# A change to a kernel

A Trainium2 kernel in raw Bass. Each change is traced through the code before it is run; then its result is given, and at the end why.

## The inputs

From the reference program:

~~~python
D_MODEL = 1024
BATCH = 1
SEQ = 512
DEPTH = 2
DEC_BATCH = 8
DEC_SEQ = 1
PAST_LEN = 2048
PAGE_SIZE = 128
N_A = DEPTH // 2
N_B = DEPTH - N_A
MIX_W = D_MODEL
MEM_W = D_MODEL // 4
TOK_W = MIX_W - MEM_W
H_A = 6
DH_A = TOK_W // H_A
H_B = 6
DV_B = TOK_W // H_B
DQK_B = DV_B // 2
H_M = 4
DH_M = MEM_W // H_M
N_MEM = 256
CHUNK = 128
Q_BLOCK = 128
N_GROUPS = 4
EXP_PER_GROUP = 4
N_EXPERTS = N_GROUPS * EXP_PER_GROUP
TOP_K_IN_GROUP = 2
D_EXPERT = D_MODEL // 4
ALPHA = (2.0 * DEPTH) ** 0.25
BETA = (8.0 * DEPTH) ** -0.25
LN_EPS = 1e-5
F32 = jnp.float32
A_SPLITS = (TOK_W, TOK_W, TOK_W, TOK_W, H_A, H_A, MEM_W)
B_SPLITS = (2 * H_B * DQK_B, MEM_W)
KV_SPLITS = (2 * H_B * DQK_B, H_B * DV_B)
A_IN = sum(A_SPLITS)
B_IN = sum(B_SPLITS)
KV_W = sum(KV_SPLITS)
kernel_name = 'yoco_mlstm_diffattn_hmoe_step'
~~~

The reference program's inputs, by name, type and shape:

~~~text
x_prompt: float32 [1, 512, 1024]
x_sample: float32 [8, 1, 1024]
mem_prompt: float32 [1, 256, 1024]
cache_mem_k: float32 [2, 8, 256, 4, 64]
cache_mem_v: float32 [2, 8, 256, 4, 64]
state_mlstm_C: float32 [1, 8, 6, 128, 128]
state_mlstm_n: float32 [1, 8, 6, 128]
state_mlstm_m: float32 [1, 8, 6]
cache_k: float32 [160, 128, 2, 6, 64]
cache_v: float32 [160, 128, 6, 128]
page_table: int32 [8, 16]
w_in_a: float32 [1, 1024, 3340]
b_igate: float32 [1, 6]
b_fgate: float32 [1, 6]
w_in_b: float32 [1, 1024, 1024]
lambda_qk: float32 [1, 4, 64]
subln_g: float32 [1, 128]
w_kv_shared: float32 [1024, 1536]
w_mem_kv: float32 [2, 1024, 512]
w_out: float32 [2, 1024, 1024]
ln_mix_g: float32 [2, 1024]
ln_mix_b: float32 [2, 1024]
ln_ffn_g: float32 [2, 1024]
ln_ffn_b: float32 [2, 1024]
w_group: float32 [2, 1024, 4]
b_group: float32 [2, 4]
w_router: float32 [2, 1024, 16]
b_router: float32 [2, 16]
w_e1: float32 [2, 16, 1024, 256]
w_e3: float32 [2, 16, 1024, 256]
w_e2: float32 [2, 16, 256, 1024]
~~~

## The kernel

This version passes the check below. Parts that the changes do not touch are left out, as marked.

~~~python
from contextlib import ExitStack
import numpy as np
import concourse.bass as bass
import concourse.mybir as mybir
F32 = mybir.dt.float32
I32 = mybir.dt.int32
U32 = mybir.dt.uint32
ALU = mybir.AluOpType
ACT = mybir.ActivationFunctionType
AX = mybir.AxisListType
P = 128
D = 1024
KC = D // P
SEQ = 512
NB = 8
TOK = SEQ + NB
HALF = TOK // 2
PT = SEQ // P
NT = PT + 1
H = 6
HM = 4
DM = 64
NMEM = 256
MT = NMEM // P
TOKW = 768
QSCALE = float(P) ** -0.5
# ... lines 27 to 92 left out
    def link(self, eng, ins):
        self.n += 1
        ins.then_inc(self.sem, 1)
        eng.wait_ge(self.sem, self.n)
def build(nc, I, O, stop=None):
    ctx = ExitStack()
    with ctx:
# ... lines 100 to 109 left out
        XT = sb("XT", [P, KC, TOK])
        CAT = sb("CAT", [P, KC, TOK])
        MEMKT = sb("MEMKT", [P, 2, MT, NMEM])
        MEMV = sb("MEMV", [P, 2, MT, NMEM])
        MQ = sb("MQ", [P, MT, TOK])
# ... lines 115 to 128 left out
        out_done = sem("out_done")
# ... lines 130 to 133 left out
        stores = [0]
        def store(eng, dst, src):
            stores[0] += 1
            eng.dma_start(dst, src).then_inc(out_done, 16)
# ... lines 138 to 140 left out
            for u in units:
                u["n"] = units_done[0]
                units_done[0] += 1
                evac[u["by"]] += 1
                u["emptied"] = evac[u["by"]]
            return units
        def bank_of(u):
            return PB[u["n"] % 4]
        def quarter_outs(width, dsts, funcs):
            return [(lambda b, j=j: b[32 * j:32 * j + NB, 0:width // 4], dsts[j], funcs[j]) for j in range(4)]
        def natural_unit(slab_n, t, outs, by, col=0, width=512, src=XT):
            r = rows(t)
            return dict(slab=slab_n, m=r, w=width, by=by, quarters=t == PT,
                        lhsT=lambda w, k: src[:, k, t * P:t * P + r],
                        rhs=lambda w, k: w[:, k, col:col + width], outs=outs)
        XS = nc.dram_tensor("XS", (ROWS, D), F32, kind="Internal").ap()
        YS = nc.dram_tensor("YS", (ROWS, D), F32, kind="Internal").ap()
        lent = []
        def sem_a(name):
            lent.append(nc.alloc_semaphore(name))
            return lent[-1]
        WHR = 6
        wh_in = [sem_a(f"wh_in{i}") for i in range(WHR)]
        x_in = [sem_a("x_in0"), sem_a("x_in1")]
        wg_in, consts_in, small_in, mem_in, rest_in = (sem_a(n) for n in ("wg_in", "consts_in", "small_in", "mem_in", "rest_in"))
        xs_zero, mk_done, mk_evac = sem_a("xs_zero"), sem_a("mk_done"), sem_a("mk_evac")
# ... lines 167 to 172 stand in the diff
        state_in = [sem_a("state_in0"), sem_a("state_in1")]
        state_out = [sem_a("state_out0"), sem_a("state_out1")]
        vs_out, vb_in, cb_new = sem_a("vs_out"), sem_a("vb_in"), sem_a("cb_new")
        norm_in, prod_ready, qc_ready, sm_out, ns_ready = (sem_a(n) for n in ("norm_in", "prod_ready", "qc_ready", "sm_out", "ns_ready"))
        WH = at("WH", 0, [P, WHR, KC, 256])
        QK = at("QK", 49152, [P, 2 * H, TOK])
        V1 = at("V1", 74112, [P, NT, H, P + 1])
        SO = at("SO", 89600, [P, NT, TOKW])
        MEMT = at("MEMT", 104960, [P, KC, NMEM])
        DEC = at("DEC", 113152, [P, 1280])
        IG = at("IG", 118272, [H, TOK])
        FG = at("FG", 120352, [H, TOK])
        GC = at("GC", 122432, [H, SEQ])
        ROWM = at("ROWM", 124480, [H, SEQ])
        SRC = at("SRC", 126528, [H, SEQ])
        ROWA = at("ROWA", 128576, [H, TOK])
        DG = at("DG", 130656, [H, 3 * H * NB + H])
        COLS = at("COLS", 131264, [P, 2, PT, H])
        WS = at("WS", 131456, [P, PT, H])
        SBC = at("SBC", 131552, [P, 3, H, NB])
        SR = at("SR", 132128, [H, 3, NB])
        SLM = at("SLM", 132224, [H, 2, NB])
        DEN = at("DEN", 132288, [P, 2, PT])
        PR = at("PR", 132320, [P, 2, NB])
        WG = at("WG", 132384, [P, KC, 2 * H])
        SMP = at("SMP", 132768, [P, H, 5, NB])
        MB = at("MB", 133728, [P, SEQ])
        cat_all = CAT[:, :, :].rearrange("p k n -> p (k n)")
        ZERO = cat_all[:, 4 * TOK:4 * TOK + D]
        MKN = cat_all[:, H * TOK:H * TOK + 4 * NMEM].rearrange("p (l t n) -> p l t n", l=2, t=MT)[:, 0]
# ... lines 203 to 205 left out
        CB = xspare[:, 1536:3584].rearrange("p (s b d) -> p s b d", s=2, b=NB)
        VB = xspare[:, 3584:4608].rearrange("p (b d) -> p b d", b=NB)
        SW = xspare[:, 4608:4608 + 8 * H * NB].rearrange("p (s h b) -> p s h b", s=8, h=H)
# ... lines 209 to 243 left out
        def sample_unit(n, dsts, func, bank):
            return [dict(slab=n, m=NB, w=256, by="act", bank=bank, quarters=True,
                         lhsT=lambda w, k: XT[:, k, SEQ:TOK], rhs=lambda w, k: w[:, k, :],
# ... lines 247 to 251 left out
        def mem_units(c, banks):
            dst = (MKN, MEMV[:, 0, :, :])[c]
# ... lines 254 to 275 left out
        for u in order:
            u["prev"] = on_bank.get(u["bank"])
# ... lines 278 to 289 left out
        with nc.Block() as block:
            @block.sync
            def _(sp):
# ... lines 293 to 297 left out
                def state(h):
                    if h >= 2:
                        sp.wait_ge(state_out[h % 2], 16 * (h // 2))
                    sp.dma_start(CB[:, h % 2, :, :], I["C"][:, :, h, :].rearrange("b p d -> p b d")).then_inc(state_in[h % 2], 16)
                def state_back(h):
                    sp.wait_ge(cb_new, h + 1)
                    sp.dma_start(O["C_s"][:, :, h, :].rearrange("b p d -> p b d"), CB[:, h % 2, :, :]).then_inc(state_out[h % 2], 16)
                def maxima(h):
                    sp.dma_start(MB[:, :], MROWS[h:h + 1, :].broadcast_to([P, SEQ])).then_inc(mb_in, 16)
# ... lines 307 to 310 left out
                def values(h):
                    if h > 0:
                        sp.wait_ge(cb_new, h)
                    sp.dma_start(VB[:, :, :].rearrange("p b d -> p (b d)"), VROWS[h:h + 1, :].broadcast_to([P, NB * P])).then_inc(vb_in, 16)
# ... lines 315 to 321 left out
                sp.dma_start(SW[:, 0, :, :], I["nT"]).then_inc(norm_in, 16)
# ... lines 323 to 328 left out
                maxima(0)
                weights(4)
                weights(5)
                values_back(0)
                values(0)
                sp.dma_start(MEMT[:, :, :], I["memT"]).then_inc(mem_in, 16)
                sp.dma_start(WR[:, :, :, :], I["w_r"]).then_inc(rest_in, 16)
                sp.dma_start(PG[:, :], I["pages"]).then_inc(rest_in, 16)
                sp.wait_ge(gates_d, 1)
                store(sp, O["m_p"], ROWA[:, SEQ - 1:SEQ])
                store(sp, O["m_s"], SLM[:, 1, :])
                for h in range(H):
                    if h + 1 < H:
                        sp.wait_ge(e_ready, h + 1)
                        maxima(h + 1)
                    if h > 0:
                        state_back(h - 1)
                        values(h)
                    for n in (WHR + 2 * h, WHR + 2 * h + 1):
                        if n < NWH:
                            weights(n)
                    if 0 < h and h + 1 < H:
                        state(h + 1)
                    if h in (1, 3):
                        values_back((h + 1) // 2)
                sp.wait_ge(ns_ready, H)
# ... lines 355 to 369 stand in the diff
                    for u in units:
                        if u["prev"] is not None:
                            pe.wait_ge(*emptied(u["prev"]))
                        if u.get("gates"):
                            pe.wait_ge(wg_in, 16)
                            for k in range(KC):
                                if k % 4 == 0:
                                    pe.wait_ge(x_in[k // 4], 16)
                                for j in range(4):
                                    last = nc.tensor.matmul(PB[u["bank"]][32 * j:32 * j + H, 0:HALF], WG[:, k, H * (j // 2):H * (j // 2) + H],
                                                            XT[:, k, (j % 2) * HALF:(j % 2 + 1) * HALF], start=(k == 0), stop=(k == KC - 1))
                            last.then_inc(proj_done, 1)
                            continue
                        n = u["slab"]
                        pe.wait_ge(wh_in[n % WHR], 16 * (n // WHR + 1))
                        w = wh(n)
                        for k in range(KC):
                            if u.get("quarters"):
                                for j in range(4):
                                    last = nc.tensor.matmul(PB[u["bank"]][32 * j:32 * j + NB, 0:64], u["lhsT"](w, k), u["rhs"](w, k)[:, j * 64:(j + 1) * 64],
                                                            start=(k == 0), stop=(k == KC - 1))
                                continue
                            last = nc.tensor.matmul(PB[u["bank"]][:, 0:u["w"]], u["lhsT"](w, k), u["rhs"](w, k),
                                                    start=(k == 0), stop=(k == KC - 1))
                        last.then_inc(proj_done, 1)
                def turned_keys():
                    for t in range(MT):
                        pe.wait_ge(*emptied(after_num[5][t]))
                    for a in range(MT):
                        for t in range(MT):
                            last = nc.tensor.transpose(PB[4][:, (a * MT + t) * P:(a * MT + t + 1) * P], MKN[:, t, a * P:(a + 1) * P], ident)
# ... lines 401 to 414 left out
                for h in range(H):
# ... lines 416 to 427 left out
                    else:
                        pe.wait_ge(sm_out, h)
# ... lines 430 to 458 left out
                    for b in range(NB):
                        last = nc.tensor.matmul(SMALLS[:, 4 * NB + b:4 * NB + b + 1], CB[:, h % 2, b, :],
# ... lines 461 to 469 left out
            def _(act):
# ... lines 471 to 500 left out
                for h in range(H):
# ... lines 502 to 509 left out
                    nc.scalar.activation(CN[:, h, :], PB[7][:, 0:P + 1], ACT.Copy, scale=QSCALE).then_inc(cn_out, 1)
# ... lines 511 to 517 left out
                    nc.scalar.activation(CAT[:, h, 0:SEQ], PB[6][:, :], ACT.Copy).then_inc(tokt_out, 1)
# ... lines 519 to 521 left out
            def _(dve):
                def link(ins):
                    dve_chain.link(dve, ins)
                ttt, tsc, stt = nc.vector.tensor_tensor, nc.vector.tensor_scalar, nc.vector.scalar_tensor_tensor
# ... lines 526 to 541 left out
                link(stt(FG[:, :], FG[:, :], 0.0, ROWA[:, :], ALU.min, ALU.subtract))
                link(nc.vector.tensor_tensor_scan(GC[:, :], FG[:, 0:SEQ], SRC[:, :], 0.0, ALU.add, ALU.add))
                link(ttt(SRC[:, :], IG[:, 0:SEQ], GC[:, :], ALU.subtract))
# ... lines 545 to 547 left out
                ttt(ROWA[:, 0:SEQ], GC[:, :], ROWM[:, :], ALU.add).then_inc(gates_c, 1)
                empty(first_v[1:2])
                link(ttt(SLM[:, 0, :], FG[:, SEQ:TOK], SMALL[0:H, 2:2 + NB], ALU.add))
                link(ttt(SLM[:, 1, :], SLM[:, 0, :], IG[:, SEQ:TOK], ALU.max))
                ttt(SR[:, 0, :], SLM[:, 0, :], SLM[:, 1, :], ALU.subtract)
                ttt(SR[:, 1, :], IG[:, SEQ:TOK], SLM[:, 1, :], ALU.subtract).then_inc(gates_c, 1)
# ... lines 554 to 556 left out
                for q in range(3):
                    ttt(DG[:, q * H * NB:(q + 1) * H * NB].rearrange("p (h b) -> p h b", h=H),
                        SR[:, q:q + 1, :].broadcast_to([H, H, NB]),
                        const("ident", 0, H, 0, H).unsqueeze(2).broadcast_to([H, H, NB]), ALU.mult)
# ... lines 561 to 563 left out
                nc.vector.tensor_copy(SBC[:, :, :, :].rearrange("p q h b -> p (q h b)"), PB[7][:, 64:64 + 3 * H * NB])
                link(nc.vector.tensor_copy(COLS[:, :, :, :].rearrange("p q j h -> p (q j h)"), PB[7][:, 0:2 * PT * H]))
                ttt(WS[:, :, :], COLS[:, 0, :, :], PB[7][:, 64 + 3 * H * NB:64 + 3 * H * NB + H].unsqueeze(1).broadcast_to([P, PT, H]),
# ... lines 567 to 569 left out
                prev, new, floor = SBC[:, 0, :, :], SBC[:, 1, :, :], SBC[:, 2, :, :]
                nT, n_new, kd, qk, den, rden, unused, acc = (SW[:, i, :, :] for i in range(8))
# ... lines 572 to 576 left out
                def products(h):
# ... lines 578 to 580 left out
                    q8, k8 = QK[:, h, SEQ:TOK], QK[:, H + h, SEQ:TOK]
                    if h > 0:
                        dve.wait_ge(qc_ready, h)
                    ttt(PR[:, 0, :], q8, k8, ALU.mult)
                    ttt(PR[:, 1, :], q8, nT[:, h, :], ALU.mult).then_inc(prod_ready, 1)
                    stt(kd[:, h, :], k8, QSCALE, new[:, h, :], ALU.mult, ALU.mult)
                    link(ttt(n_new[:, h, :], prev[:, h, :], nT[:, h, :], ALU.mult))
                    ttt(n_new[:, h, :], n_new[:, h, :], kd[:, h, :], ALU.add).then_inc(ns_ready, 1)
                    dve.wait_ge(ns_ready, h + 1)
                def update(h):
                    new_c = CB[:, h % 2, :, :]
                    link(ttt(new_c, new_c, prev[:, h, :].unsqueeze(2).broadcast_to([P, NB, P]), ALU.mult))
                    dve.wait_ge(vb_in, 16 * (h + 1))
                    link(ttt(VB[:, :, :], VB[:, :, :], kd[:, h, :].unsqueeze(2).broadcast_to([P, NB, P]), ALU.mult))
                    ttt(new_c, new_c, VB[:, :, :], ALU.add).then_inc(cb_new, 1)
                exponents(0)
                for h in range(H):
                    dve.wait_ge(exp_done, h + 1)
                    for j in range(PT):
                        last = ttt(decay(j)[:, 0:P], decay(j)[:, 0:P], const("upper"), ALU.mult)
                    link(last)
                    dve.wait_ge(qk_ready, h + 1)
                    for j in range(PT):
                        last = stt(decay(j), qk_bank(j), QSCALE, decay(j), ALU.mult, ALU.mult)
                    last.then_inc(p_ready, 1)
                    products(h)
                    if h > 0:
                        update(h - 1)
                    empty(before_num[h])
                    dve.wait_ge(num_ready, h + 1)
                    nc.vector.tensor_copy(DEN[:, 0, 0:3], PB[4][:, P:P + 2 * (P + 1) + 1:P + 1])
                    link(nc.vector.tensor_copy(DEN[:, 0, 3:4], PB[5][:, P:P + 1]))
                    link(stt(DEN[:, 0, :], DEN[:, 0, :], -1.0, DEN[:, 0, :], ALU.mult, ALU.max))
                    link(ttt(DEN[:, 0, :], DEN[:, 0, :], COLS[:, 1, :, h], ALU.max))
                    link(nc.vector.reciprocal(DEN[:, 1, :], DEN[:, 0, :]))
                    for u in before_num[2 * (h // 2)]:
                        dve.wait_ge(*emptied(u))
                    for i in range(PT):
                        last = stt(SO[:, i, h * P:(h + 1) * P], num_of(i)[:, 0:P], DEN[:, 1, i:i + 1], SO[:, i, h * P:(h + 1) * P],
                                   ALU.mult, ALU.mult)
                    last.then_inc(tok_ready, 1)
                    if h + 1 < H:
                        exponents(h + 1)
# ... lines 624 to 642 stand in the diff
                pool.wait_ge(wh_in[1], 16)
                for g in range(ROWS // P):
                    pool.dma_start(XS[g * P:(g + 1) * P, :], ZERO).then_inc(xs_zero, 16)
                for g in range(NG, ROWS // P):
                    pool.dma_start(YS[g * P:(g + 1) * P, :], ZERO).then_inc(xs_zero, 16)
                pool.wait_ge(xs_zero, 16 * (2 * (ROWS // P) - NG))
        xres_in = sem("xres_in")
        ms_ready, ms_max, ms_exp, ms_norm = sem("ms_ready"), sem("ms_max"), sem("ms_exp"), sem("ms_norm")
        mt_ready, mt_out, mo_ready, mo_out = sem("mt_ready"), sem("mt_out"), sem("mo_ready"), sem("mo_out")
        cm_in, qm_ready = sem("cm_in"), sem("qm_ready")
        ss_ready, ss_max, ss_exp = sem("ss_ready"), sem("ss_max"), sem("ss_exp")
        st2_ready, st2_out, so_ready, so_diag, sf_ready = (
            sem(n) for n in ("st2_ready", "st2_out", "so_ready", "so_diag", "sf_ready"))
        def memory_attention(l):
            with ExitStack() as st:
                PM = sb(f"PM{l}", [P, 2, PT, NMEM], c=st)
                PMT = sb(f"PMT{l}", [P, 2, MT, SEQ], c=st)
                MX = sb(f"MX{l}", [P, 2, 3, PT], c=st)
                QM = sb(f"QM{l}", [P, MT, NB, 32], c=st)
                CMK = sb(f"CMK{l}", [P, NB, MT, NMEM], c=st)
                CMV = sb(f"CMV{l}", [P, NB, MT, NMEM], c=st)
                PSM = sb(f"PSM{l}", [P, 2, NMEM], c=st)
                PST = sb(f"PST{l}", [P, 2, MT * P], c=st)
                OM = sb(f"OM{l}", [P, 2, NMEM], c=st)
                SX = sb(f"SX{l}", [P, 2, 4], c=st)
                b4, b2 = HM * l, 2 * l
                def score_bank(hh, t):
# ... lines 670 to 681 stand in the diff
                            sp.dma_start(X[0:NB, PT, :], I["xs"]).then_inc(xres_in, 16)
                    @block.tensor
                    def _(pe):
                        def scores(hh):
                            if hh >= 2:
                                pe.wait_ge(ms_exp, b4 + hh - 1)
                            for t in range(PT):
                                last = nc.tensor.matmul(score_bank(hh, t), MQ[head_rows(hh), hh // 2, t * P:(t + 1) * P],
                                                        MEMKT[head_rows(hh), l, hh // 2, :], start=True, stop=True)
                            last.then_inc(ms_ready, 1)
                        def sample_scores():
                            pe.wait_ge(cm_in, 32 * (l + 1))
                            pe.wait_ge(qm_ready, l + 1)
                            pe.wait_ge(ms_exp, b4 + HM)
                            for g in range(2):
                                for a in range(MT):
                                    for j in range(4):
                                        last = nc.tensor.matmul(PB[2 * g][32 * j:32 * j + 32, 0:NMEM], QM[:, a, 4 * g + j, :],
                                                                CMK[:, 4 * g + j, a, :], start=(a == 0), stop=(a == MT - 1))
                                last.then_inc(ss_ready, 1)
                        scores(0)
                        scores(1)
                        for hh in range(HM):
                            pe.wait_ge(ms_norm, b4 + hh + 1)
                            if hh > 0:
                                pe.wait_ge(mt_out, 2 * (b4 + hh))
# ... lines 708 to 719 left out
                            for m in range(MT):
                                last = nc.tensor.matmul(PB[6 + hh % 2][head_rows(hh), :], MEMV[:, l, m, hh * DM:(hh + 1) * DM],
# ... lines 722 to 730 left out
                            pe.wait_ge(st2_out, b2 + g + 1)
                            for m in range(MT):
                                for j in range(4):
                                    last = nc.tensor.matmul(PB[6 + g][32 * j:32 * j + 32, 0:NMEM],
                                                            PST[:, g, m * P + 32 * j:m * P + 32 * j + 32], CMV[:, 4 * g + j, m, :],
                                                            start=(m == 0), stop=(m == MT - 1))
                            last.then_inc(so_ready, 1)
                        for g in range(2):
                            pe.wait_ge(so_diag, b2 + g + 1)
                            for a in range(MT):
                                last = nc.tensor.matmul(PB[1 + 2 * g][:, a * 4:a * 4 + 4], OM[:, g, a * P:(a + 1) * P],
                                                        const("group_of"), start=True, stop=True)
                            last.then_inc(sf_ready, 1)
                    @block.scalar
                    def _(act):
                        def exponentials(hh):
                            act.wait_ge(ms_max, b4 + hh + 1)
                            for t in range(PT):
                                last = nc.scalar.activation(PM[:, hh % 2, t, :], score_bank(hh, t), ACT.Exp, scale=SSCALE,
                                                            bias=MX[:, hh % 2, 0, t:t + 1], accum_out=MX[:, hh % 2, 1, t:t + 1])
                            last.then_inc(ms_exp, 1)
                        exponentials(0)
                        for hh in range(HM):
                            if hh + 1 < HM:
                                exponentials(hh + 1)
# ... lines 756 to 761 stand in the diff
                            act.wait_ge(ss_max, b2 + g + 1)
                            nc.scalar.activation(PSM[:, g, :], PB[2 * g][:, 0:NMEM], ACT.Exp, scale=SSCALE, bias=SX[:, g, 0:1],
                                                 accum_out=SX[:, g, 1:2]).then_inc(ss_exp, 1)
                    @block.vector
                    def _(dve):
                        def link(ins):
                            dve_chain.link(dve, ins)
                        link(nc.vector.memset(QM[:, :, :, :], 0.0))
# ... lines 770 to 775 stand in the diff
                                dve.wait_ge(ms_norm, b4 + hh - 1)
                            for c in range(2):
                                last = nc.vector.tensor_reduce(MX[:, hh % 2, 2, 2 * c:2 * c + 2],
                                                               PB[2 * (hh % 2) + c][:, :].rearrange("p (t n) -> p t n", t=2),
                                                               AX.X, ALU.max)
                            link(last)
                            nc.vector.tensor_scalar(MX[:, hh % 2, 0, :], MX[:, hh % 2, 2, :], -SSCALE, None, ALU.mult).then_inc(ms_max, 1)
                        maximum(0)
                        maximum(1)
                        for hh in range(HM):
                            dve.wait_ge(ms_exp, b4 + hh + 1)
                            link(nc.vector.reciprocal(MX[:, hh % 2, 2, :], MX[:, hh % 2, 1, :]))
# ... lines 788 to 793 stand in the diff
                                maximum(hh + 2)
                        for g in range(2):
                            dve.wait_ge(ss_ready, b2 + g + 1)
                            link(nc.vector.tensor_reduce(SX[:, g, 2:3], PB[2 * g][:, 0:NMEM], AX.X, ALU.max))
                            nc.vector.tensor_scalar(SX[:, g, 0:1], SX[:, g, 2:3], -SSCALE, None, ALU.mult).then_inc(ss_max, 1)
                        for g in range(2):
                            dve.wait_ge(st2_ready, b2 + g + 1)
                            nc.vector.tensor_copy(PST[:, g, :], PB[4 + g][:, 0:MT * P]).then_inc(st2_out, 1)
                        for g in range(2):
                            link(nc.vector.reciprocal(SX[:, g, 3:4], SX[:, g, 1:2]))
                            dve.wait_ge(so_ready, b2 + g + 1)
                            nc.vector.scalar_tensor_tensor(OM[:, g, :], PB[6 + g][:, 0:NMEM], SX[:, g, 3:4], const("memdiag"),
                                                           ALU.mult, ALU.mult).then_inc(so_diag, 1)
                        for g in range(2):
                            dve.wait_ge(sf_ready, b2 + g + 1)
                            nc.vector.tensor_copy(CAT[:, H:H + MT, SEQ + 4 * g:SEQ + 4 * g + 4],
                                                  PB[1 + 2 * g][:, 0:8].rearrange("p (a b) -> p a b", a=MT))
        half_in = [sem(f"half_in{i}") for i in range(4)]
        wv_in = [sem(f"wv_in{c}") for c in range(3)]
        kv_out = sem("kv_out")
        ln_in, mm_ready, mm_used, var_ready, sd_ready, xn_ready = (
            sem(n) for n in ("ln_in", "mm_ready", "mm_used", "var_ready", "sd_ready", "xn_ready"))
        xt_ready, xt_out, lgt_ready, lgt_out, lg_ready = (
            sem(n) for n in ("xt_ready", "xt_out", "lgt_ready", "lgt_out", "lg_ready"))
        norms = [0]
        def norm_steps(nc, dve, t, n, LNS, GB):
# ... lines 820 to 829 left out
            dve_chain.link(dve, nc.vector.reciprocal(st[:, 15:16], st[:, 14:15]))
# ... lines 831 to 860 left out
        cat_flat = CAT[:, :, :].rearrange("p k n -> p (k n)")
# ... lines 862 to 884 left out
        def output_and_norm(l):
            with ExitStack() as st:
                GB = at(f"GBM{l}", 122880, [P, 2, D])
                LNS = at(f"LNSM{l}", 131072, [P, 2, 20])
                LT = at(f"LT{l}", 131232, [20, TOK])
# ... lines 890 to 894 left out
                with nc.Block() as block:
                    @block.sync
                    def _(sp):
                        for c, name in enumerate(("ln_mix_g", "ln_mix_b")):
                            sp.dma_start(GB[:, c, :], I[name][l:l + 1, :].broadcast_to([P, D])).then_inc(ln_in, 16)
# ... lines 900 to 912 left out
                    def _(pe):
                        pe.wait_ge(wout_in, 32 * (l + 1))
                        for i in range(NT + 1):
                            if i < NT:
# ... lines 917 to 919 left out
                                for c in range(2):
                                    for k in range(KC):
                                        if t < PT:
                                            last = nc.tensor.matmul(PB[2 * (i % 2) + c][:, :], CAT[:, k, t * P:(t + 1) * P],
                                                                    w_out(c)[:, k, :], start=(k == 0), stop=(k == KC - 1))
                                            continue
                                        for j in range(4):
                                            last = nc.tensor.matmul(PB[2 * (i % 2) + c][32 * j:32 * j + NB, 0:P], CAT[:, k, SEQ:TOK],
# ... lines 928 to 954 left out
                    def _(act):
                        for i, t in enumerate(ORDER):
                            deviation_step(nc, act, t, n0 + i, LNS)
                            if i == NT - 1:
                                act.wait_ge(lgt_ready, 2 * l + 1)
                                nc.scalar.activation(LT[:, 0:(PT - 1) * P], PB[2][0:20, 0:(PT - 1) * P], ACT.Copy)
                                nc.scalar.activation(LT[:, SEQ:TOK], PB[2][0:20, 3 * P:3 * P + NB], ACT.Copy).then_inc(lgt_out, 1)
# ... lines 962 to 986 left out
        def route(l, R):
# ... lines 988 to 992 left out
            with nc.Block() as block:
                @block.sync
                def _(sp):
                    if l == 0:
                        sp.wait_ge(mem1_out, 4)
                        sp.dma_start(O["mem_k"][1].rearrange("(t p) d -> p t d", p=P), MKN1).then_inc(mem1_kept, 16)
                        sp.dma_start(O["mem_v"][1].rearrange("(t p) d -> p t d", p=P), MEMV[:, 1, :, :]).then_inc(mem1_kept, 16)
# ... lines 1000 to 1014 left out
                    nc.tensor.matmul(PB[3][:, 0:NT * NE], const("before"), MS[:, 2, :, :].rearrange("p t e -> p (t e)"),
                                     start=True, stop=False)
# ... lines 1017 to 1028 left out
                def _(act):
# ... lines 1030 to 1033 left out
                    if l == 0:
                        for n in range(4):
                            c, t = divmod(n, MT)
                            act.wait_ge(mem1_ready, n + 1)
                            nc.scalar.activation((MKN1, MEMV[:, 1, :, :])[c][:, t, :], PB[(0, 1, 5, 6)[n]][:, 0:256], ACT.Copy).then_inc(mem1_out, 1)
# ... lines 1039 to 1048 left out
                def _(dve):
                    def link(ins):
                        dve_chain.link(dve, ins)
                    tt, ts, stt, red = nc.vector.tensor_tensor, nc.vector.tensor_scalar, nc.vector.scalar_tensor_tensor, nc.vector.tensor_reduce
                    def pick(out, x, m, tmp, first):
# ... lines 1054 to 1056 left out
                        link(tt(fours(tmp), fours(x), m.unsqueeze(2).broadcast_to(shape), ALU.is_equal))
                        link(stt(tmp, tmp, -99.0, const("iota4")[:, 0:4 * m.shape[1]], ALU.mult, ALU.add))
                        link(red(first, fours(tmp), AX.X, ALU.min))
                        link(tt(fours(out), fours(tmp), first.unsqueeze(2).broadcast_to(shape), ALU.is_equal))
# ... lines 1061 to 1073 left out
                    link(stt(by_tile(x4), by_tile(one)[:, :, 4:20], -1e30, LG[:, :, 4:20], ALU.mult, ALU.add))
                    pick(two, x4, low, O4[:, 2, :], M4[:, 1, :])
                    for q, hot in enumerate((by_tile(one)[:, :, 4:20], by_tile(two))):
                        last = tt(MS[:, q, :, :].rearrange("p t (g k) -> p t g k", g=4), hot.rearrange("p t (g k) -> p t g k", g=4),
                                  GHV[:, :, :].unsqueeze(3).broadcast_to([P, NT, 4, 4]), ALU.mult)
# ... lines 1079 to 1090 left out
                    link(stt(KEY[:, 0, :], count[:, FIXED:NE], float(NE), const("iotaov")[:, FIXED:NE], ALU.mult, ALU.subtract))
                    link(tt(SORT[:, 0, :, :], KEY[:, 0, :].unsqueeze(1).broadcast_to(square), KEY[:, 0, :].unsqueeze(2).broadcast_to(square), ALU.is_gt))
                    link(red(KEY[:, 1, :], SORT[:, 0, :, :], AX.X, ALU.add))
                    link(tt(OH[:, :, :], KEY[:, 1, :].unsqueeze(2).broadcast_to(square), const("iotaov")[:, 0:NR].unsqueeze(1).broadcast_to(square), ALU.is_equal))
                    link(tt(SORT[:, :, :, :], OH[:, :, :].unsqueeze(1).broadcast_to([P, 2, NR, NR]),
                            places[:, :, FIXED:NE].unsqueeze(2).broadcast_to([P, 2, NR, NR]), ALU.mult))
# ... lines 1097 to 1101 left out
                    link(tt(past, start.unsqueeze(2).broadcast_to([P, NE, 7]),
                            const("past").unsqueeze(1).broadcast_to([P, NE, 7]), ALU.is_gt))
# ... lines 1104 to 1107 left out
                    link(stt(zero, first_row, -float(ROWS0), cap, ALU.add, ALU.add))
                    link(stt(start, start, float(OVR), zero, ALU.mult, ALU.subtract))
                    every = [P, NT, NE]
                    dve.wait_ge(rk_ready, 2 * l + 2)
                    link(tt(RK[:, 0, :, :], rk, cap.unsqueeze(1).broadcast_to(every), ALU.is_ge))
                    link(tt(RK[:, 0, :, :], RK[:, 0, :, :], start.unsqueeze(1).broadcast_to(every), ALU.mult))
                    link(tt(RK[:, 0, :, :], rk, RK[:, 0, :, :], ALU.add))
                    link(tt(RK[:, 0, :, :], RK[:, 0, :, :], first_row.unsqueeze(1).broadcast_to(every), ALU.add))
# ... lines 1116 to 1120 left out
                    tt(T4[:, 0, :, :], LG[:, :, 0:4], by_tile(top)[:, :, 0:1].broadcast_to([P, NT, 4]), ALU.subtract).then_inc(rt_exp, 1)
# ... lines 1122 to 1124 left out
                    link(tt(SORT[:, 0, :, :], OH[:, :, :].rearrange("p e q -> p q e"), const("iotaov")[:, FIXED:NE].unsqueeze(1).broadcast_to(square), ALU.mult))
# ... lines 1126 to 1129 left out
                    link(tt(of, upto.unsqueeze(1).broadcast_to([P, OVER, NE]), const("iotaov").unsqueeze(2).broadcast_to([P, OVER, NE]), ALU.is_le))
# ... lines 1131 to 1135 left out
                    link(nc.vector.reciprocal(SW2[:, 3, :], SW2[:, 3, :]))
                    dve.wait_ge(rt_done, 2 * l + 2)
                    link(ts(SW2[:, 1, :], SW2[:, 0, :], 1.0, None, ALU.add))
                    link(nc.vector.reciprocal(SW2[:, 1, :], SW2[:, 1, :]))
# ... lines 1140 to 1347 left out
        def combination(l, R):
# ... lines 1349 to 1354 left out
            def on_sp(sp):
                sp.wait_ge(y_all, l + 1)
                for c, name in enumerate(("ln_ffn_g", "ln_ffn_b")):
                    sp.dma_start(GB[:, c, :], I[name][l:l + 1, :].broadcast_to([P, D])).then_inc(ln_in, 16)
# ... lines 1359 to 1399 left out
            def on_dve(dve, first_tile=None):
                stt = nc.vector.scalar_tensor_tensor
                def residual(i):
# ... lines 1403 to 1410 left out
                    dve_chain.link(dve, stt(x, x, ALPHA, y0, ALU.mult, ALU.add))
                    stt(x, y1, WT2[0:r, 1, t:t + 1], x, ALU.mult, ALU.add, accum_out=st[:, 0:1]).then_inc(sum_done, 1)
                    dve.wait_ge(sum_done, NT * l + i + 1)
                    nc.vector.tensor_scalar(st[:, 2:3], st[:, 0:1], -1.0 / D, None, ALU.mult).then_inc(var_ready, 1)
                def normed(i):
# ... lines 1416 to 1419 left out
                    dve_chain.link(dve, nc.vector.reciprocal(st[:, 15:16], st[:, 14:15]))
                    dve_chain.link(dve, stt(x, x, st[:, 2:3], GB[0:r, 0, :], ALU.add, ALU.mult))
                    stt(x, x, st[:, 15:16], GB[0:r, 1, :], ALU.mult, ALU.add).then_inc(xn_ready, 1)
# ... lines 1423 to 1464 left out
        Q12 = at("Q12", 81920, [P, H, TOK])
        K12 = at("K12", 94400, [P, H, TOK])
# ... lines 1467 to 1494 left out
        PP = CAT[:, :, :].rearrange("p k n -> p (k n)")[:, 0:2 * PAST].rearrange("p (g q n) -> p g q n", g=2, q=PAGES)
# ... lines 1496 to 1507 left out
        for c in range(3):
            units.append(dict(slab=c, place=Q_AT[c], m=NB, w=256, by="act", quarters=True,
                              lhsT=lambda w, k: XT[:, k, SEQ:TOK], rhs=lambda w, k: w[:, k, :],
# ... lines 1511 to 1513 left out
        units.append(dict(by="dve", outs=[(lambda b, f=f, q=q: b[DM * q:DM * q + DM, NB * f:NB * f + NB],
                                           QD[DM * q:DM * q + DM, f, :, 2 * f + q], ACT.Copy) for f in range(H) for q in range(2)]))
# ... lines 1516 to 1553 left out
        for hh in range(HM):
# ... lines 1555 to 1570 left out
        before, now, at_stream, at_softmax, last_at = [], 0.0, 0, 0, 0.0
# ... lines 1572 to 1661 left out
        with nc.Block() as block:
# ... lines 1663 to 1711 left out
            def _(pool):
# ... lines 1713 to 1715 left out
                pool.dma_start(O["k12"], K12[:, :, :]).then_inc(kv_out, 16)
                pool.dma_start(O["v"][0:SEQ, :].rearrange("(t p) d -> p t d", p=P), VN[:, 0:PT, :]).then_inc(kv_out, 16)
                pool.dma_start(O["v"][SEQ:TOK, :], VN[0:NB, PT, :]).then_inc(kv_out, 16)
                pool.wait_ge(kv_out, 48)
            @block.tensor
            def _(pe):
# ... lines 1722 to 1922 left out
                for k, (kind, n) in enumerate(items):
# ... lines 1924 to 1974 left out
                    elif kind == "memv":
                        pe.wait_ge(mt_out, 2 * (HM + n + 1))
                        for m in range(MT):
                            last = nc.tensor.matmul(PB[2 * (n % 2)][head_rows(n), :], MEMV[:, 1, m, n * DM:(n + 1) * DM],
# ... lines 1979 to 1982 left out
            def _(act):
# ... lines 1984 to 2049 left out
                for k, (kind, n) in enumerate(items):
# ... lines 2051 to 2077 left out
                    elif kind == "post":
                        act.wait_ge(ot_ready, n + 1)
                        nc.scalar.activation(CAT[:, n, 0:SEQ], post_bank(n)[:, :], ACT.Copy, scale=SMALL[:, 10:11]).then_inc(ot_out, 1)
# ... lines 2081 to 2085 left out
                    elif kind == "memv":
                        act.wait_ge(mo_ready, HM + n + 1)
                        nc.scalar.activation(CAT[head_rows(n), H + n // 2, 0:SEQ], PB[2 * (n % 2)][head_rows(n), :], ACT.Copy).then_inc(mo_out, 1)
                samples(len(items))
            @block.vector
            def _(dve):
                def link(ins):
                    dve_chain.link(dve, ins)
# ... lines 2094 to 2104 left out
                def samples(k):
                    for kind, *a in before[k]:
# ... lines 2107 to 2129 left out
                        elif kind == "cmv":
                            g = a[0]
                            link(nc.vector.reciprocal(SX[:, g, 3:4], SX[:, g, 1:2]))
# ... lines 2133 to 2135 left out
                        elif kind == "cmf":
                            g = a[0]
                            dve.wait_ge(sf_ready, 3 + g)
                            nc.vector.tensor_copy(CAT[:, H:H + MT, SEQ + 4 * g:SEQ + 4 * g + 4],
                                                  PB[6 + g][:, 0:8].rearrange("p (a b) -> p a b", a=MT)).then_inc(cf_done, 1)
                        elif kind == "vown":
# ... lines 2142 to 2144 left out
                            link(nc.vector.reciprocal(SD[:, g, 13:14], SD[:, g, 12:13]))
# ... lines 2146 to 2158 left out
                        elif kind == "sq":
                            nc.vector.tensor_tensor(OS[:, 1, :, :], OS[:, 0, :, :], OS[:, 0, :, :], ALU.mult).then_inc(sq_ready, 1)
                            dve.wait_ge(sq_sd, 1)
                            link(nc.vector.reciprocal(OS[:, 3, :, :], OS[:, 2, :, :]))
                            link(nc.vector.tensor_tensor(OS[:, 0, :, :], OS[:, 0, :, :], OS[:, 3, :, :], ALU.mult))
                            link(nc.vector.tensor_scalar(CAT[:, 0:H, SEQ:TOK], OS[:, 0, :, :], SMALL[:, 10:11], 1.0 - LAM_INIT, ALU.mult, ALU.mult))
# ... lines 2165 to 2182 left out
                def scaled(h):
                    nc.vector.scalar_tensor_tensor(tokens_of(h), tokens_of(h), 1.0 - LAM_INIT,
                                                   SS[:, 2, h, :].unsqueeze(2).broadcast_to([P, PT, P]), ALU.mult, ALU.mult).then_inc(on_ready, 1)
# ... lines 2186 to 2195 left out
                def mem_normalise(hh):
                    dve.wait_ge(ms_exp, HM + hh + 1)
                    link(nc.vector.reciprocal(MX[:, hh % 2, 2, :], MX[:, hh % 2, 1, :]))
# ... lines 2199 to 2218 left out
                for k, (kind, n) in enumerate(items):
                    if kind != "weights":
                        samples(k)
                    if kind == "unit":
                        unit(n)
                        if n == K_ALL - 1:
                            dve.wait_ge(proj_act, act_by(K_ALL))
                            dve.wait_ge(proj_dve, dve_by(K_ALL))
                            nc.vector.tensor_copy(KNEW[:, :, :], K12[:, :, SEQ:TOK]).then_inc(qd_ready, 1)
                        if n == nu - 1:
                            dve.wait_ge(proj_act, act_by(nu))
                            dve.wait_ge(proj_dve, dve_by(nu))
                            for hh in range(HM):
                                last = nc.vector.tensor_copy(QM[head_rows(hh), hh // 2, :, hh], MQ[head_rows(hh), hh // 2, SEQ:TOK])
# ... lines 2233 to 2236 left out
                    elif kind == "weights":
                        h, i = turns[n]
                        dve.wait_ge(de_ready, n + 1)
                        link(nc.vector.reciprocal(MD[:, n % 2, 2, :], MD[:, n % 2, 1, :]))
# ... lines 2241 to 2247 left out
                    elif kind == "values":
                        if n == 17:
                            dve.wait_ge(rms_sd, 1)
                            link(nc.vector.reciprocal(SS[:, 2, 0:POSTS, :], SS[:, 1, 0:POSTS, :]))
                        if n - 17 in range(POSTS):
                            scaled(n - 17)
                        if n == len(turns) - 1:
                            dve.wait_ge(rms_sd, 2)
                            link(nc.vector.reciprocal(SS[:, 2, POSTS:H, :], SS[:, 1, POSTS:H, :]))
# ... lines 2257 to 2274 left out
        with nc.Block() as block:
            @block.sync
            def _(sp):
# ... lines 2278 to 2280 left out
                for i, t in enumerate(ORDER):
                    sp.wait_ge(xn_ready, combine1["first"] + i + 1)
                    store(sp, O["y"][t * P:t * P + rows(t), :], X[0:rows(t), t, :])
                sp.wait_ge(out_done, 16 * stores[0])
# ... lines 2285 to 2301 left out
OUTS = {
    "y": (TOK, D), "k12": (P, H, TOK), "v": (TOK, TOKW),
    "C_s": (NB, P, H, P), "CN_p": (P, H, P + 1), "m_p": (H, 1), "m_s": (H, NB), "n_s": (P, H, NB),
    "mem_k": (2, NMEM, 256), "mem_v": (2, NMEM, 256),
# ... lines 2306 to 2346 left out
def prepare(nc, inputs, stop=None):
    arrays, I, O = {}, {}, {}
    for name, a in lay_out(inputs).items():
        arrays["in_" + name] = a
        I[name] = nc.dram_tensor("in_" + name, a.shape, mybir.dt.from_np(a.dtype), kind="ExternalInput").ap()
    for name, shape in OUTS.items():
        O[name] = nc.dram_tensor("out_" + name, shape, F32, kind="ExternalOutput").ap()
    build(nc, I, O, stop)
    return arrays
def kernel(**inputs):
# ... lines 2357 to 2363 left out
    k = o["k12"].transpose(2, 1, 0).reshape(TOK, 2, H, DM)
    return tuple(np.ascontiguousarray(a) for a in (
        y[:SEQ].reshape(1, SEQ, D), y[SEQ:].reshape(NB, 1, D),
        o["mem_k"].reshape(2, 1, NMEM, HM, DM), o["mem_v"].reshape(2, 1, NMEM, HM, DM),
        o["CN_p"][:, :, :P].transpose(1, 0, 2)[None, None], o["CN_p"][:, :, P].T[None, None], o["m_p"][:, 0][None, None],
        k[:SEQ][None], v[:SEQ].reshape(1, SEQ, H, P),
        o["C_s"].transpose(0, 2, 1, 3)[None], o["n_s"].transpose(2, 1, 0)[None], o["m_s"].T[None],
        k[SEQ:].reshape(NB, 1, 2, H, DM), v[SEQ:].reshape(NB, 1, H, P)))
~~~

## The check

Each version is built for the chip and then run in the instruction-level simulator with its race detector on. The run must end, and the outputs must be finite and agree with the reference within bounds. A version can fail by a data race, a semaphore race, a deadlock, NaN or inf, wrong values, a read of memory that it has not written, or a refusal by the build. The simulator fills memory that was never written with NaN and refuses most reads of bytes that still belong to an earlier tile. The race detector takes semaphore waits and drains, with what follows from them, as order. Queue order serves between TensorE's matmuls and transposes, except in the row-tile case below; on another engine it does not order a compute instruction's write after an earlier compute instruction's read, whatever the distance. It also counts as data races, when nothing orders them, two engines on one PSUM bank and 32-partition quadrant, reads included; two matmuls from different row tiles of one tiling mode into one bank and quadrant; and two Pool instructions in which different Q7 cores both read or both write the same 16 partitions, the cores being counted from each operand's start partition. A wait on an engine's compute instruction covers its earlier compute instructions. Most reads of SBUF or PSUM bytes last written under another tensor's name are refused, padding included.

## Change 1, to the kernel above

~~~diff
--- before.py
+++ after.py
@@ -167,6 +167,7 @@
         gates_a, gates_b, gates_c, gates_d = sem_a("gates_a"), sem_a("gates_b"), sem_a("gates_c"), sem_a("gates_d")
         cols_ready, cols_out, ws_arg, ws_ready = sem_a("cols_ready"), sem_a("cols_out"), sem_a("ws_arg"), sem_a("ws_ready")
         row_out, mb_in, e_ready, exp_done = sem_a("row_out"), sem_a("mb_in"), sem_a("e_ready"), sem_a("exp_done")
+        smp_done = sem_a("smp_done")
         qk_ready, p_ready, num_ready, tok_ready = sem_a("qk_ready"), sem_a("p_ready"), sem_a("num_ready"), sem_a("tok_ready")
         tokt_ready, tokt_out = sem_a("tokt_ready"), sem_a("tokt_out")
         kt_ready, kw_ready, cn_ready, cn_out = sem_a("kt_ready"), sem_a("kw_ready"), sem_a("cn_ready"), sem_a("cn_out")
@@ -355,15 +356,11 @@
                 store(sp, O["n_s"], SW[:, 1, :, :])
                 sp.wait_ge(cn_out, H)
                 store(sp, O["CN_p"], CN[:, :, :])
-                state_back(H - 1)
                 sp.wait_ge(proj_act, evac["act"])
                 sp.wait_ge(proj_dve, evac["dve"])
                 store(sp, O["mem_k"][0].rearrange("(t p) d -> p t d", p=P), MKN)
-                store(sp, O["mem_v"][0].rearrange("(t p) d -> p t d", p=P), MEMV[:, 0, :, :])
                 for c in range(2):
                     sp.dma_start(WOUT0[:, c, :, :], I["w_out"][0][:, :, c * 512:(c + 1) * 512]).then_inc(wout_in, 16)
-                sp.wait_ge(out_done, 16 * stores[0])
-                sp.wait_ge(rest_in, 32)
             @block.tensor
             def _(pe):
                 def project(units):
@@ -624,19 +621,6 @@
                     empty(after_num[h])
                     dve.wait_ge(qc_ready, h + 1)
                     nc.vector.tensor_copy(SMP[:, h, :, :].rearrange("p a b -> p (a b)"), SMALLS).then_inc(sm_out, 1)
-                update(H - 1)
-                dve.wait_ge(sm_out, H)
-                link(stt(qk, SMP[:, :, 0, :], QSCALE, new, ALU.mult, ALU.mult))
-                link(ttt(den, SMP[:, :, 1, :], prev, ALU.mult))
-                link(ttt(den, den, qk, ALU.add))
-                link(stt(den, den, -1.0, den, ALU.mult, ALU.max))
-                link(ttt(den, den, floor, ALU.max))
-                link(nc.vector.reciprocal(rden, den))
-                link(ttt(rden, rden, SMP[:, :, 3, :], ALU.mult))
-                link(ttt(qk, qk, SMP[:, :, 2, :], ALU.mult))
-                link(ttt(acc, SMP[:, :, 4, :], prev, ALU.mult))
-                link(ttt(acc, acc, qk, ALU.add))
-                ttt(CAT[:, 0:H, SEQ:TOK], acc, rden, ALU.mult)
             @block.gpsimd
             def _(pool):
                 pool_chain.link(pool, nc.gpsimd.memset(ZERO, 0.0))
@@ -670,12 +654,19 @@
                     return PB[2 * (hh % 2) + t // 2][:, (t % 2) * NMEM:(t % 2 + 1) * NMEM]
                 def head_rows(hh):
                     return slice(DM * (hh % 2), DM * (hh % 2) + DM)
+                stored_keys = stores[0]
                 with nc.Block() as block:
                     @block.sync
                     def _(sp):
+                        store(sp, O["mem_v"][0].rearrange("(t p) d -> p t d", p=P), MEMV[:, 0, :, :])
                         sp.dma_start(CMK[:, :, :, :], I["cmK"][l]).then_inc(cm_in, 16)
                         sp.dma_start(CMV[:, :, :, :], I["cmV"][l]).then_inc(cm_in, 16)
                         if l == 0:
+                            sp.wait_ge(cb_new, H)
+                            sp.dma_start(O["C_s"][:, :, H - 1, :].rearrange("b p d -> p b d"), CB[:, (H - 1) % 2, :, :]).then_inc(state_out[(H - 1) % 2], 16)
+                            sp.wait_ge(out_done, 16 * stores[0])
+                            sp.wait_ge(rest_in, 32)
+                            sp.wait_ge(smp_done, 1)
                             sp.wait_ge(state_out[0], 48)
                             sp.wait_ge(state_out[1], 48)
                             sp.dma_start(X[:, 0:PT, :], I["x"].rearrange("(t p) d -> p t d", p=P)).then_inc(xres_in, 16)
@@ -756,6 +747,8 @@
                             act.wait_ge(mt_ready, b4 + hh + 1)
                             nc.scalar.activation(PMT[:, hh % 2, 1, :], PB[5][:, :], ACT.Copy).then_inc(mt_out, 1)
                             act.wait_ge(mo_ready, b4 + hh + 1)
+                            if hh == 0:
+                                act.wait_ge(out_done, 16 * stored_keys)
                             nc.scalar.activation(CAT[head_rows(hh), H + hh // 2, 0:SEQ], PB[6 + hh % 2][head_rows(hh), :],
                                                  ACT.Copy).then_inc(mo_out, 1)
                         for g in range(2):
@@ -770,6 +763,29 @@
                         for hh in range(HM):
                             last = nc.vector.tensor_copy(QM[head_rows(hh), hh // 2, :, hh], MQ[head_rows(hh), hh // 2, SEQ:TOK])
                         last.then_inc(qm_ready, 1)
+                        ttt, stt = nc.vector.tensor_tensor, nc.vector.scalar_tensor_tensor
+                        prev, new, floor = SBC[:, 0, :, :], SBC[:, 1, :, :], SBC[:, 2, :, :]
+                        n_new, kd, qk, den, rden, unused, acc = (SW[:, i, :, :] for i in range(1, 8))
+                        def last_state():
+                            h = H - 1
+                            new_c = CB[:, h % 2, :, :]
+                            link(ttt(new_c, new_c, prev[:, h, :].unsqueeze(2).broadcast_to([P, NB, P]), ALU.mult))
+                            dve.wait_ge(vb_in, 16 * (h + 1))
+                            link(ttt(VB[:, :, :], VB[:, :, :], kd[:, h, :].unsqueeze(2).broadcast_to([P, NB, P]), ALU.mult))
+                            ttt(new_c, new_c, VB[:, :, :], ALU.add).then_inc(cb_new, 1)
+                        def sample_heads():
+                            dve.wait_ge(sm_out, H)
+                            link(stt(qk, SMP[:, :, 0, :], QSCALE, new, ALU.mult, ALU.mult))
+                            link(ttt(den, SMP[:, :, 1, :], prev, ALU.mult))
+                            link(ttt(den, den, qk, ALU.add))
+                            link(stt(den, den, -1.0, den, ALU.mult, ALU.max))
+                            link(ttt(den, den, floor, ALU.max))
+                            link(nc.vector.reciprocal(rden, den))
+                            link(ttt(rden, rden, SMP[:, :, 3, :], ALU.mult))
+                            link(ttt(qk, qk, SMP[:, :, 2, :], ALU.mult))
+                            link(ttt(acc, SMP[:, :, 4, :], prev, ALU.mult))
+                            link(ttt(acc, acc, qk, ALU.add))
+                            ttt(CAT[:, 0:H, SEQ:TOK], acc, rden, ALU.mult).then_inc(smp_done, 1)
                         def maximum(hh):
                             dve.wait_ge(ms_ready, b4 + hh + 1)
                             if hh >= 2:
@@ -788,6 +804,10 @@
                             for t in range(PT):
                                 last = nc.vector.tensor_scalar(PM[:, hh % 2, t, :], PM[:, hh % 2, t, :], MX[:, hh % 2, 2, t:t + 1], None, ALU.mult)
                             last.then_inc(ms_norm, 1)
+                            if hh == 0:
+                                last_state()
+                            elif hh == 1:
+                                sample_heads()
                             dve.wait_ge(mt_ready, b4 + hh + 1)
                             nc.vector.tensor_copy(PMT[:, hh % 2, 0, :], PB[4][:, :]).then_inc(mt_out, 1)
                             if hh + 2 < HM:
~~~

### Trace

1. The hunks in order.
   - Semaphores: adds `smp_done`.
   - First-block SP tail: drops `state_back(H - 1)`, the `mem_v` store, `out_done >= 16 * stores[0]` and `rest_in >= 32`.
   - First-block DVE tail: drops `update(H - 1)` and the sample-head chain (SW, SMP, SBC, CB, VB, CAT columns 512..519).
   - Memory block, SP: takes `stored_keys = stores[0]`, issues the `mem_v` store, then for l = 0 waits `cb_new`, stores C_s of head 5, and waits `out_done`, `rest_in`, `smp_done`, `state_out` before the load of X.
   - Memory block, ACT: at hh = 0 waits `out_done >= 16 * stored_keys` before writing CAT.
   - Memory block, DVE: defines `last_state` and `sample_heads`, and calls them at hh = 0 and hh = 1.

2. `smp_done` is incremented once, by `ttt(CAT[:, 0:H, SEQ:TOK], acc, rden, ALU.mult).then_inc(smp_done, 1)`, and waited for at 1. Only one increment can meet that wait.

3. Removed waits at the first block's end. `out_done` there guaranteed that every store had landed, the MKN store included. `rest_in` covered the loads of WR and PG. Both return on SP in the memory block, before X is loaded. `state_back(H - 1)` also held the loads of WOUT0 until `cb_new` was 6; they now wait on `ns_ready`, `cn_out`, `proj_act` and `proj_dve`. WOUT0's address and the PE reads of head 5 are in left-out lines, so whether that lost wait matters cannot be decided here.

4. Do the moved DVE formulas name the same slots? Before, eight names ran over `range(8)`, with `nT` at 0. Now seven run over `range(1, 8)`: n_new 1, kd 2, qk 3, den 4, rden 5, unused 6, acc 7. The indices agree. Operands are all SBUF, with three-dimensional patterns and a legal engine. `n_s` stores slot 1, which the moved code does not write.

5. `last_state` for h = 5 uses CB slot 1. Its values load is number 6, so `vb_in >= 96` is the full total; `values(5)` waited `cb_new >= 5`, reached by `update(4)` in the loop's h = 5 trip. PE's reads of CB for head 5 precede `qc_ready` 6, which DVE waited for before its SMALLS copy. The two multiplies before the add are linked, so the add sees finished inputs. Then `cb_new` becomes 6.

6. Could X be loaded over live CB, VB or SW? SP waits `cb_new >= H`, stores CB slot 1, and waits `state_out[0] >= 48` and `state_out[1] >= 48`. Slot 0 has heads 0, 2, 4 and slot 1 has 1, 3, 5: three stores of 16 each. `smp_done >= 1` covers the last DVE reads of SW, and `out_done >= 16 * stores[0]` the store of `n_s`. That load is ordered.

7. Is there a cycle? SP issues the CMK and CMV loads before any new wait. DVE reaches `last_state` after `ms_exp` for hh = 0, which needs PE scores 0 and ACT only. ACT's `out_done` wait needs stores already issued. `sample_heads` needs `sm_out >= 6`, reached in the first block. No engine waits on an instruction behind its own wait, so no deadlock appears.

8. What must ACT's new wait protect? MKN is `cat_all[:, H * TOK ...]` with l = 0: flat elements 3120 to 3631, which is CAT[:, 6, 0:512]. At hh = 0 ACT writes `CAT[head_rows(hh), H + hh // 2, 0:SEQ]`, partitions 0..63 of those same bytes. The store `O["mem_k"][0] ... MKN` is now the last store in the first block and is no longer awaited there. The ACT wait is the only printed order between that DMA read and this write. Heads 2 and 3 write CAT[:, 7], outside MKN; head 1 writes partitions 64..127 of chunk 6, later on the same ACT queue and covered by the same wait.

9. Is the count exact? Let S be `stored_keys`, taken before the block is traced. It counts every store up to `mem_k`. Waiting for 16S would be sound if only those S stores could have incremented `out_done`. But SP's first instruction in the block is `store(sp, O["mem_v"][0]..., MEMV[:, 0, :, :])`, and `store` does `eng.dma_start(dst, src).then_inc(out_done, 16)`. That is store S + 1, on the same semaphore, issued before ACT gets to its wait and with nothing holding it back until that wait has passed.

10. Can the extra increments fill the count? Reachable total is 16(S + 1). With `mem_v` fully landed and `mem_k` at 0, the value is 16(S - 1) + 16 = 16S, and ACT passes with the key store still reading MKN. Partial counts mix likewise, since each DMA engine adds its own +1. The Trainium skill's DMA page states that completion is not FIFO per issuing engine and that two in-flight DMAs sharing a semaphore can satisfy a wait before the earlier one has landed. Being later on the SP queue therefore does not close it. The old code had no such case: its final wait was for the total of all stores.

11. Does some other line put the key store before the `mem_v` store? Between `store(... MKN)` and it, SP issues only the two WOUT0 loads, without a wait. The block boundary is an engine matter; nothing printed there waits on `out_done`, and a DMA's landing is known by its semaphore. SP's own full wait comes after the `mem_v` store, so it orders nothing for ACT. ACT's earlier waits in this block come from PE (`mt_ready`, `mo_ready`) and DVE (`ms_max`). The wait can thus be met by different sets of increments.

12. SP's own `out_done >= 16 * stores[0]` is evaluated after the `mem_v` store is counted, so it asks for 16(S + 1), the total so far. Later stores come after it on SP. That wait is exact.

13. Weighing. The ambiguous `out_done` wait on ACT holds on every schedule, as the extra store is always unordered with it. The unordered write of CAT over MKN follows from it, one instruction later, so the semaphore race is met first. The WOUT0 question remains undecided. The forecast is a report of a semaphore race on `out_done`.

Verdict before the run: it fails with a semaphore race (chance of passing: 8 in 100).

### Result

The version failed with a semaphore race.

~~~text
SemaphoreRace: Activation (I-2141) waits for semaphore $103 out_done >= 80, which can be met by SP (I-102) (incremented it to 16), SP (I-103) (incremented it to 32), SP (I-167) (incremented it to 48), SP (I-169) (incremented it to 64), SP (I-172) (incremented it to 80) and also by SP (I-103) (incremented it to 32), SP (I-167) (incremented it to 48), SP (I-169) (incremented it to 64), SP (I-172) (incremented it to 80), SP (I-1990) (incremented it to 96): on hardware the wait may pass after either.
~~~

## Trying a fix

Steps 9 to 11 found it: S is 5, `out_done >= 80` in Activation (I-2141) counts through `mem_k`, SP (I-172), while `mem_v`, SP (I-1990), raises the total to 96. The wait has to count that store too: 16 * (stored_keys + 1).

~~~diff
--- before.py
+++ after.py
@@ -749,5 +749,5 @@
                             act.wait_ge(mo_ready, b4 + hh + 1)
                             if hh == 0:
-                                act.wait_ge(out_done, 16 * stored_keys)
+                                act.wait_ge(out_done, 16 * (stored_keys + 1))
                             nc.scalar.activation(CAT[head_rows(hh), H + hh // 2, 0:SEQ], PB[6 + hh % 2][head_rows(hh), :],
                                                  ACT.Copy).then_inc(mo_out, 1)
~~~

At 96 all six stores must have landed, so the key store has finished reading MKN before CAT is written. SP waits for the same total before going on, so its later stores follow the counted ones. No cycle appears, since the `mem_v` store is issued before any wait of its block. The risk left is a fault hidden behind this one, chiefly the WOUT0 loads, whose address is left out; they likely lie in finished slab space. Chance of passing: 85 in 100.

The patched version passed the check.

The run confirms that a wait for 96 is unambiguous; it was not run on a chip. The patch cures the fault but adds more order than needed: ACT's write over MKN now also waits for the `mem_v` store, which reads only MEMV, and that overlap is given up. The forecast's place for WOUT0 was a guess at left-out lines; the pass does not prove the address. No second printed place needs mending. Counting the `mem_v` store is not the only way, although the try says that the wait "has to" do so: a semaphore of its own for the key store would serve too.

## Why change 1 failed

The deciding rule is the checker's: an increment that a wait did not count, and that can fill the count in place of a counted one, is safe only when it is ordered after the wait or after the increments that the wait counted. The `mem_v` store was ordered after neither. Before the change, SP's `sp.wait_ge(out_done, 16 * stores[0])` at the end of the first block asked for the total of all stores, and the memory block came after it.

A chip would be exposed too (not run). By the Trainium skill's DMA page, completion is not FIFO per issuing engine, and two DMAs in flight on one semaphore can fill a wait early. ACT could then write `CAT[:, 6, 0:512]` while the key store still reads MKN.

The trace in hindsight. The forecast was right; step 9 and the partial counts of step 10 decided it.

Step 7 is false where it says `ms_exp` "needs PE scores 0 and ACT only": `exponentials(0)` also waits on `ms_max` from DVE's `maximum(0)`, which comes earlier on DVE, so no cycle follows.

Step 10's case of `mem_v` fully landed with `mem_k` at 0 is false on a chip. Both stores go out from SP with 128 partitions outermost, so both use the same 16 DMA engines, and on each ring a later packet's write comes after an earlier packet's read. The danger there is the mix of partial counts: one engine has finished both stores while another has not finished the key store.

Step 9's "before ACT gets to its wait" is a guess about timing; the race needs only that nothing orders the two. Step 5's `qc_ready` producer and step 2's single increment rest on left-out lines. The WOUT0 doubt in step 3 closes for the checker, since the patched version keeps those loads unchanged and passed.

To carry over. When a wait asks for only part of a semaphore's increments, check that each increment it does not count is ordered after the wait or after the increments that it counts. If one is not, order it so, count it in the wait as well, or give the DMA being awaited a semaphore of its own.
